# A change to a kernel

A Trainium2 kernel in Tile. Each change is traced through the code before it is run; then its result is given, and at the end why.

## The inputs

From the reference program:

~~~python
D_MODEL = 1024
BATCH = 1
SEQ = 512
DEPTH = 4
DEC_BATCH = 8
DEC_SEQ = 1
PAST_LEN = 512
PAGE_SIZE = 128
N_MIXERS = 3
N_A = (DEPTH + 2) // 3
N_B = (DEPTH + 1) // 3
N_C = DEPTH // 3
NSA_HEADS = 16
NSA_KV_HEADS = 4
NSA_GROUP = NSA_HEADS // NSA_KV_HEADS
HEAD_DIM = D_MODEL // NSA_HEADS
Q_WIDTH = NSA_HEADS * HEAD_DIM
KV_WIDTH = NSA_KV_HEADS * HEAD_DIM
NSA_IN = Q_WIDTH + 6 * KV_WIDTH + 3 * NSA_HEADS
CMP_LEN = 32
CMP_STRIDE = 16
SLC_BLOCK = 64
TOP_N = 16
WINDOW = 512
Q_BLOCK = 128
FORCE_BONUS = 1e3
ATTN_SCALE = HEAD_DIM ** -0.5
NEG_INF = -1e30
GMLP_WIDTH = D_MODEL
GMLP_GROUPS = 8
GMLP_GROUP_DIM = GMLP_WIDTH // GMLP_GROUPS
GMLP_CHUNK = 128
HGRN_EXPAND = 128
HGRN_HEADS = D_MODEL // HGRN_EXPAND
HGRN_DK = HGRN_EXPAND
HGRN_DV = D_MODEL // HGRN_HEADS
HGRN_WIDTH = HGRN_HEADS * HGRN_DK
HGRN_CHUNK = 64
FFN_HIDDEN = ((8 * D_MODEL + 3 * 256 - 1) // (3 * 256)) * 256
DEEPNORM_ALPHA = (2 * DEPTH) ** 0.25
DEEPNORM_BETA = (8 * DEPTH) ** -0.25
~~~

The reference program's inputs, by name, type and shape:

~~~text
x_prompt: float32 [1, 512, 1024]
x_sample: float32 [8, 1, 1024]
cache_cmp_kv: float32 [2, 40, 128, 2, 4, 64]
cache_slc_kv: float32 [2, 40, 128, 2, 4, 64]
cache_win_kv: float32 [2, 8, 512, 2, 4, 64]
state_hgrn: float32 [1, 8, 8, 128, 128]
page_table: int32 [8, 4]
ln_gain: float32 [4, 2, 1024]
ln_bias: float32 [4, 2, 1024]
ffn_w_in: float32 [4, 1024, 5632]
ffn_w_out: float32 [4, 2816, 1024]
nsa_w_in: float32 [2, 1024, 2608]
nsa_b_gate: float32 [2, 48]
nsa_w_cmp: float32 [2, 2, 32, 64, 64]
nsa_pe_cmp: float32 [2, 2, 32, 64]
nsa_w_out: float32 [2, 1024, 1024]
gmlp_w_in: float32 [1, 1024, 2048]
gmlp_b_in: float32 [1, 2048]
gmlp_ln_v: float32 [1, 2, 1024]
gmlp_w_sp: float32 [1, 8, 128, 128]
gmlp_b_sp: float32 [1, 8, 128]
gmlp_w_out: float32 [1, 1024, 1024]
hgrn_w_in: float32 [1, 1024, 4096]
hgrn_lb_logits: float32 [4, 1024]
hgrn_norm_gain: float32 [1, 128]
hgrn_w_out: float32 [1, 1024, 1024]
~~~

## The kernel

This version passes the check below. Parts that the changes do not touch are left out, as marked.

~~~python
from contextlib import ExitStack
import concourse.bass as bass
import concourse.tile as tile
from concourse import mybir
from concourse._compat import with_exitstack
FT = mybir.dt.float32
FR = mybir.dt.float32r
I32 = mybir.dt.int32
AF = mybir.ActivationFunctionType
OP = mybir.AluOpType
AX = mybir.AxisListType
DEPTH = 4
TP, TS = 512, 8
T = TP + TS
HS = ((0, 256), (256, 520))
ALPHA = (2 * DEPTH) ** 0.25
EPS = 1e-5
CH = (8, 7, 7)
PLAIN = 3
NFF = sum(CH)
SLOTS = 39
WM, WV = 3, 0
HORD, HF, HW, BUILD, SW0, SWAIT, HRATE, EARLY = (0, 1, 2, 3), 6, 1, 3, 0, 8, 2, 6
LAG, PVLAG, DEFER = 2, 3, 1
RATE, RATE2, CRATE, STEPS = 4, 4, 1, 1
CWAIT, EWAIT, AHEAD, QWAIT = 8, 5, 5, 2
LN_EXP, SIGMOID, GELU, SILU = 6, 2, 10, 18
FACTORS = ("A11", "S2", "S1", "A12", "S3", "S4", "A22")
SUMS = {4: "S1", 5: "S2", 6: "S3"}
HALF = T // 2
def chain(*gs):
    for g in gs:
        yield from g
def alternate(*gs):
    live = list(gs)
    while live:
        for x in list(live):
            try:
                next(x)
                yield
            except StopIteration:
                live.remove(x)
def wait(n):
    for _ in range(n):
        yield
def step(g, n):
    for _ in range(n):
        next(g, None)
def run(g):
    for _ in g:
        pass
class Weights:
    def __init__(self, net):
        self.net, self.nc = net, net.nc
        self.items, self.raw, self.ready, self.sums = [], {}, {}, {}
        self.steps, self.pos = [], {}
        self.nd = self.n = 0
        self.rawn, self.ahead = 3, 5
        self.sub = (None, None)
    def plan(self, aps):
        i0 = len(self.items)
        for ap in aps:
            i = len(self.items)
            self.items.append((ap,))
            for p in range(-(-ap.shape[1] // 512)):
                self.add((i, p), lambda i=i, p=p: self.part(i, p))
        return list(range(i0, len(self.items)))
    def plan_pairs(self, pairs):
        i0 = len(self.items)
        for n, pair in enumerate(pairs):
            i = len(self.items)
            self.items.append(pair)
            for q, name in enumerate(FACTORS):
                early = SUMS.get(q) if n + 1 < len(pairs) else None
                def step(i=i, q=q, name=name, early=early, first=n == 0):
                    if q == 0:
                        for x in ("S1", "S2", "S3", "S4") if first else ("S4",):
                            self.sum(i, x)
                    self.factor(i, name)
                    if early:
                        self.sum(i + 1, early)
                self.add((i, name), step)
        return list(range(i0, len(self.items)))
    def add(self, key, f):
        self.pos[key] = len(self.steps)
        self.steps.append((key, f))
    def dma(self):
        ts = []
        for ap in self.items[self.nd]:
            t = self.net.flat(FT)
            self.nc.sync.dma_start(t[:, :ap.shape[1]], ap)
            ts.append(t)
        self.raw[self.nd] = ts
        self.nd += 1
    def taken(self, i):
        while self.nd <= i:
            self.dma()
        return self.raw[i]
    def split(self, key, src, eng):
        n = src.shape[1]
        t = self.net.flat(FR)
        h, l = t[:, :n], t[:, 512:512 + n]
        self.nc.scalar.copy(h, src)
        (eng or self.nc.vector).tensor_sub(l, src, h.bitcast(FT))
        self.ready[key] = h, l
    def part(self, i, p):
        n = self.items[i][0].shape[1]
        self.split((i, p), self.taken(i)[0][:, 512 * p:min(n, 512 * p + 512)], self.sub[p])
    def quarter(self, i, r, c):
        return self.taken(i)[r][:, 512 * c:512 * c + 512]
    def sum(self, i, name):
        q = lambda r, c: self.quarter(i, r - 1, c - 1)
        t = self.sums[i, name] = self.net.fsum()
        g = self.nc.gpsimd
        if name == "S1":
            g.tensor_add(t, q(2, 1), q(2, 2))
        elif name == "S2":
            g.tensor_sub(t, self.sums[i, "S1"], q(1, 1))
        elif name == "S3":
            g.tensor_sub(t, q(1, 1), q(2, 1))
        else:
            g.tensor_sub(t, q(1, 2), self.sums[i, "S2"])
    def factor(self, i, name):
        if name[0] == "A":
            src = self.quarter(i, int(name[1]) - 1, int(name[2]) - 1)
        else:
            src = self.sums.pop((i, name))
        self.split((i, name), src, None)
    def need(self, *key):
        lim = min(len(self.steps), self.pos[key] + 1 + self.ahead)
        while self.n < lim:
            self.steps[self.n][1]()
            self.n += 1
        last = self.steps[lim - 1][0][0]
        while self.nd < len(self.items) and self.nd <= last + self.rawn:
            if sum(len(x) for x in self.items[last + 1:self.nd + 1]) > self.rawn:
                break
            self.dma()
        return self.ready[key]
class Split:
    def __init__(self, net):
        self.net, self.h, self.l = net, {}, {}
        self.pend = {}
    def pair(self, j):
        if j not in self.h:
            self.h[j], self.l[j] = self.net.slot(FR), self.net.slot(FR)
        return self.h[j], self.l[j]
    def put(self, k, c0, c1, src):
        h, l = self.pair(k // 2)
        self.net.split(h[:, k % 2, c0:c1], l[:, k % 2, c0:c1], src)
    def put2(self, j, c0, c1, src):
        h, l = self.pair(j)
        self.net.split(h[:, :, c0:c1], l[:, :, c0:c1], src)
    def get(self, k, c0, c1):
        for i in (c0, -k):
            if i in self.pend:
                run(self.pend.pop(i))
        return self.h[k // 2][:, k % 2, c0:c1], self.l[k // 2][:, k % 2, c0:c1]
class Net:
    def __init__(self, ctx, tc, a):
        self.tc, self.nc, self.a = tc, tc.nc, a
        self.cp = ctx.enter_context(tc.tile_pool(name="cp", bufs=1))
        self.gp = ctx.enter_context(tc.tile_pool(name="gp", bufs=SLOTS))
        self.sm = ctx.enter_context(tc.tile_pool(name="sm", bufs=2))
        self.rp = self.sm
        self.pp = ctx.enter_context(tc.tile_pool(name="pp", bufs=8, space=bass.MemoryType.PSUM))
        self.W = Weights(self)
        self.x = self.cp.tile([128, 8, T], FT, name="x")
        self.X = Split(self)
        self.par = []
        self.tab, self.regs, self.later, self.bound = None, {}, [], None
    def ps(self):
        return self.pp.tile([128, 512], FT, name="ps", tag="ps")
    def slot(self, dt=FT):
        return self.gp.tile([128, 2, 528], dt, name="g", tag="g")
    def flat(self, dt=FT):
        return self.slot(dt).rearrange("p a b -> p (a b)")
    def small(self, name, n, bufs=1, dt=FT):
        return self.sm.tile([128, n], dt, name=name, tag=name, bufs=bufs)
    def row(self):
        return self.rp.tile([128, 264], FT, name="row", tag="row", bufs=8)
    def setup(self):
# ... lines 183 to 190 left out
        self.ones = self.cp.tile([128, 128], FT, name="ones")
        nc.gpsimd.memset(self.ones, 1.0 / 1024)
        self.ones8 = self.cp.tile([128, 128], FT, name="ones8")
        nc.gpsimd.memset(self.ones8, 1.0 / 128)
        self.eps = self.cp.tile([128, 1], FT, name="eps")
        nc.gpsimd.memset(self.eps, EPS)
        self.ident = self.cp.tile([128, 128], FT, name="ident")
        nc.scalar.dma_start(self.ident, a["ident"])
        gb = self.cp.tile([128, 9, 2, 8], FT, name="lngb")
        nc.scalar.dma_start(gb, a["ln_gb"])
        self.gb = gb
        self.gn = self.cp.tile([128, 9, 8], FT, name="lngn")
        nc.gpsimd.tensor_scalar(self.gn, gb[:, :, 0, :], -0.5, None, op0=OP.mult)
        self.ptt = self.cp.tile([1, 32], I32, name="ptt")
        nc.scalar.dma_start(self.ptt, a["page_table"].rearrange("a b -> (a b)")[None, :])
        for j in range(4):
            self.X.put2(j, 0, c, self.xpair(j, 0, c))
        def rest():
            for j in range(4):
                self.X.put2(j, c, T, self.xpair(j, c, T))
                yield
        self.X.pend[c] = self.spawn(rest(), 0.5)
    def split(self, h, l, src):
        self.nc.scalar.copy(h, src)
        self.nc.vector.tensor_sub(l, src, h.bitcast(FT))
    def spawn(self, g, rate=1.0):
        self.par.append([g, rate, 0.0])
        return g
    def flush(self):
        while self.later:
            self.later.pop(0)()
    def tick(self):
        self.flush()
        for x in list(self.par):
            x[2] += x[1]
            while x[2] >= 1:
                x[2] -= 1
                try:
                    next(x[0])
                except StopIteration:
                    self.par.remove(x)
                    break
    def drain(self):
        while self.par:
            self.tick()
    def mm(self, unit, nk, R, half, ks=None, p=None):
        nc = self.nc
        c0, c1 = HS[half]
# ... lines 239 to 241 left out
        for k in ks or range(nk):
            H, L = self.W.need(unit, k // 4)
            s = slice(k % 4 * 128, k % 4 * 128 + 128)
            a, b = R.get(k, c0, c1)
            nc.tensor.matmul(p[:, :n], H[:, s], a, start=k == 0, stop=False)
            nc.tensor.matmul(p[:, :n], L[:, s], a, start=False, stop=False)
            nc.tensor.matmul(p[:, :n], H[:, s], b, start=False, stop=k == nk - 1)
            if k % 2:
                self.tick()
        return p
    @staticmethod
    def order(n, first, last):
        o = [(i, 0) for i in range(first)] + [(i, 1) for i in range(first)]
        for i in range(first, n - last):
            o += [(i, 0), (i, 1)]
        return o + [(i, 0) for i in range(n - last, n)] + [(i, 1) for i in range(n - last, n)]
    def ln(self, cols, li, sums, pair, X=None, out=None, direct=False):
        nc = self.nc
        late = []
        def rest():
            l, x, h = late.pop(0)
            nc.vector.tensor_sub(l, x, h.bitcast(FT))
        c0, c1 = cols
        n = c1 - c0
        yield from wait(WM)
        pm = self.ps()
        nc.tensor.matmul(pm[:, :n], self.ones, sums[:, :n], start=True, stop=True)
        yield
        q, sq = [], []
        for j in range(4):
            xs = pair(j, c0, c1)
            if j % 2 == 0:
                sq.append(self.flat()[:, :4 * n].rearrange("p (b t) -> p b t", b=4))
            nc.vector.tensor_sub(xs, xs, pm[:, None, :n].to_broadcast([128, 2, n]))
            nc.scalar.activation(sq[-1][:, 2 * (j % 2):2 * (j % 2) + 2], xs, AF.Square)
            if j % 2:
                yield
        for j in range(2):
            if direct:
                q += [sq[j][:, i] for i in range(4)]
            else:
                q.append(self.row()[:, :n])
                nc.vector.tensor_reduce(q[-1], sq[j].rearrange("p b t -> p t b"), op=OP.add, axis=AX.X)
            yield
        yield from wait(WV)
        pv = self.ps()
        for i, r in enumerate(q):
            nc.tensor.matmul(pv[:, :n], self.ones, r, start=i == 0, stop=i == len(q) - 1)
        y = self.row()[:, :n]
        yield
# ... lines 292 to 294 left out
        for j in range(4):
            xs = pair(j, c0, c1)
            nc.vector.tensor_mul(xs, xs, y[:, None, :].to_broadcast([128, 2, n]))
            hl = X.pair(j) if X is not None else None
            for k in (0, 1):
                g, b = (t[:, li, 2 * j + k:2 * j + k + 1] for t in (self.gn, self.gb[:, :, 1]))
                if X is not None:
                    nc.scalar.activation(hl[0][:, k, c0:c1], xs[:, k], AF.Identity, scale=g, bias=b)
                if X is None and k == 0:
                    nc.scalar.activation(xs[:, k], xs[:, k], AF.Identity, scale=g, bias=b)
                else:
                    nc.gpsimd.tensor_scalar(xs[:, k], xs[:, k], g, b, op0=OP.mult, op1=OP.add)
            if X is not None:
                late.append((hl[1][:, :, c0:c1], xs, hl[0][:, :, c0:c1]))
            elif out is not None:
                out(j, c0, c1, xs)
            if len(late) > 1:
                rest()
            yield
        while late:
            rest()
            yield
    def table(self, i):
        nc = self.nc
        if self.tab != i:
            self.tab = i
            nc.scalar.add_instruction(mybir.InstLoadActFuncSet(
                act_func_set_id=i, name=nc.get_next_instruction_name(), engine=mybir.EngineType.Activation))
    def guess(self, ys, vs):
        self.table(LN_EXP)
        for y, v in zip(ys, vs):
            self.nc.scalar.activation(y, v, AF.Ln, bias=self.eps[:, 0:1])
        for y in ys:
            self.nc.scalar.activation(y, y, AF.Exp, scale=-0.5)
    def newton(self, ys, vs):
        nc = self.nc
        ws = [self.row()[:, :y.shape[1]] for y in ys]
        for w, y, v in zip(ws, ys, vs):
            nc.vector.scalar_tensor_tensor(w, v, EPS, y, op0=OP.add, op1=OP.mult)
        for w, y in zip(ws, ys):
            nc.vector.tensor_mul(w, w, y)
        for w, y in zip(ws, ys):
            nc.vector.scalar_tensor_tensor(y, w, -3.0, y, op0=OP.add, op1=OP.mult)
    def xpair(self, j, c0, c1):
        return self.x[:, 2 * j:2 * j + 2, c0:c1]
    def add_sum(self, sums, m, blk, prev, n):
        s = sums[:, :n]
        if m == 1:
            self.nc.gpsimd.tensor_add(s, prev, blk)
        elif m > 1:
            (self.nc.vector if m == 7 else self.nc.gpsimd).tensor_add(s, s, blk)
    def out_proj(self, units, nk, R, scale, li, first=0, last=7, final=False, early=0):
        nc = self.nc
        X = Split(self)
        out = None
        if final:
            out = lambda j, c0, c1, xs: nc.sync.dma_start(self.a["yT"][:, 2 * j:2 * j + 2, c0:c1], xs)
        if li is not None:
            sums = [self.row() for h in range(2)]
        order = self.order(8, first, min(last, 8 - first) if li is not None else 0)
        ps = [self.mm(units[m], nk, R, h, range(nk - 1)) for m, h in order[:early]]
        for i, (m, h) in enumerate(order):
            p = self.mm(units[m], nk, R, h, [nk - 1], ps[i]) if i < early else self.mm(units[m], nk, R, h)
            c0, c1 = HS[h]
            n = c1 - c0
            xs = self.x[:, m, c0:c1]
            if scale is not None:
                nc.vector.scalar_tensor_tensor(xs, xs, scale, p[:, :n], op0=OP.mult, op1=OP.add)
            else:
                nc.vector.tensor_add(xs, xs, p[:, :n])
            if li is not None:
                self.add_sum(sums[h], m, xs, self.x[:, 0, c0:c1], n)
                if m == 7:
                    X.pend[c0] = self.spawn(self.ln((c0, c1), li, sums[h], self.xpair, None if final else X, out,
                                                    final and h == 1))
        if li is not None:
            self.X = X
    def plan_ffn(self, layer):
        a = self.a
        u, j0 = [], 0
        f = lambda ap: ap.rearrange("p k c -> p (k c)")
        for c, n in enumerate(CH):
            pairs = [tuple(f(a["ffn_in"][layer, j, s]) for s in range(2)) for j in range(j0, j0 + n)]
            m = PLAIN if c == 0 else 0
            u.append((self.W.plan([x for pair in pairs[:m] for x in pair]), self.W.plan_pairs(pairs[m:])))
            u.append(self.W.plan([f(a["ffn_out"][layer, m, :, j0:j0 + n]) for m in range(8)]))
            j0 += n
        return u
    def fsum(self):
        return self.fp.tile([128, HALF * 2], FT, name="fsum", tag="fsum", bufs=5)[:, :512]
    def right(self, X, B):
        nc = self.nc
        x = lambda r, c, j: self.x[:, 4 * r - 4 + 2 * j:4 * r - 2 + 2 * j, HALF * (c - 1):HALF * c]
        for n in ("T1", "T2", "T3", "T4"):
            B[n] = [self.flat(FR)[:, :4 * HALF].rearrange("p (k t) -> p k t", k=4) for _ in range(2)]
        for j in range(2):
            t = {}
            for n, o, p, q in (("T1", nc.vector, x(1, 2, j), x(1, 1, j)), ("T2", nc.vector, x(2, 2, j), "T1"),
                               ("T3", nc.gpsimd, x(2, 2, j), x(1, 2, j)), ("T4", nc.gpsimd, "T2", x(2, 1, j))):
                t[n] = self.fp.tile([128, HALF * 2], FT, name="fsum", tag="fsum", bufs=5).rearrange(
                    "p (k t) -> p k t", k=2)
                o.tensor_sub(t[n], t.get(p, p) if isinstance(p, str) else p, t[q] if isinstance(q, str) else q)
                self.split(B[n][0][:, 2 * j:2 * j + 2], B[n][1][:, 2 * j:2 * j + 2], t[n])
                yield
        for r, c in ((1, 1), (2, 1), (2, 2)):
            B[f"B{r}{c}"] = r, c
    def factor(self, X, B, name, k):
        if name[0] == "T":
            return B[name][0][:, k], B[name][1][:, k]
        r, c = int(name[1]), int(name[2])
        k += 4 * r - 4
        s = slice(HALF * (c - 1), HALF * c)
        return X.h[k // 2][:, k % 2, s], X.l[k // 2][:, k % 2, s]
    def prod(self, u, left, X, B, name, p, start=True):
        nc = self.nc
        H, L = self.W.need(u, left)
        p = p[:, :HALF]
        for k in range(4):
            s = slice(k * 128, k * 128 + 128)
            a, b = self.factor(X, B, name, k)
            nc.tensor.matmul(p, H[:, s], a, start=start and k == 0, stop=False, skip_group_check=True)
            nc.tensor.matmul(p, L[:, s], a, start=False, stop=False, skip_group_check=True)
            nc.tensor.matmul(p, H[:, s], b, start=False, stop=k == 3, skip_group_check=True)
            if k % 2:
                self.tick()
    def frow(self):
        return self.fp.tile([128, HALF], FT, name="frow", tag="frow", bufs=7)
    def gated(self, u, X, B, out, last):
        nc = self.nc
        a, b, c, d = (None,) * 4
        prod = lambda left, right, p, start=True: self.prod(u, left, X, B, right, p, start)
        a = self.ps()
        prod("A11", "B11", a)
        s1, u2, s5, g0, u3, c21 = [self.frow() for _ in range(6)]
        nc.scalar.copy(s1, a[:, :HALF])
        out()
        b = self.ps()
        prod("S2", "T2", b)
        nc.vector.tensor_add(u2, s1, b[:, :HALF])
        c = self.ps()
        prod("S1", "T1", c)
        nc.scalar.copy(s5, c[:, :HALF])
        prod("A12", "B21", a, False)
        self.table(SILU)
        nc.scalar.activation(g0, a[:, :HALF], AF.Silu)
        prod("S3", "T3", b, False)
        nc.vector.tensor_add(u3, s1, b[:, :HALF])
        nc.gpsimd.tensor_add(s5, s5, u3)
        prod("S4", "B22", c, False)
        nc.vector.tensor_add(u2, u2, c[:, :HALF])
        self.table(SILU)
        nc.scalar.activation(u2, u2, AF.Silu)
        nc.gpsimd.tensor_mul(u2, u2, s5)
        d = self.ps()
        prod("A22", "T4", d)
        nc.vector.tensor_sub(c21, u3, d[:, :HALF])
        (nc.vector if last else nc.gpsimd).tensor_mul(g0, g0, c21)
        return u2, g0
    def ffn(self, layer, u):
        nc = self.nc
        X = self.X
        if layer == 1:
            self.spawn(self.bounds())
        with self.tc.tile_pool(name="fp", bufs=1) as self.fp:
            self.ffn_body(layer, u, X)
    def ffn_body(self, layer, u, X):
        nc = self.nc
        B = {}
        right = None
        for c, n in enumerate(CH):
            hid = Split(self)
            plain, pairs = u[2 * c]
            m = len(plain) // 2
            for j, h in self.order(m, m, 0):
                c0, c1 = HS[h]
                w = c1 - c0
                pg = self.mm(plain[2 * j], 8, X, h)
                if h == 1 and right is None:
                    right = self.spawn(self.right(X, B), 1)
                pu = self.mm(plain[2 * j + 1], 8, X, h)
                g = self.row()[:, :w]
                self.table(SILU)
                nc.scalar.activation(g, pg[:, :w], AF.Silu)
                nc.vector.tensor_mul(g, g, pu[:, :w])
                hid.put(j, c0, c1, g)
            if right is not None:
                run(right)
            late = []
            def out():
                while late:
                    late.pop(0)()
            for j, pair in enumerate(pairs):
                last = j == len(pairs) - 1
                y1, y0 = self.gated(pair, X, B, out, last)
                late.append(lambda j=m + j, y=y1: hid.put(j, HALF, T, y))
                late.append(lambda j=m + j, y=y0: hid.put(j, 0, HALF, y))
            out()
            end = c == len(CH) - 1
            self.out_proj(u[2 * c + 1], n, hid, ALPHA if c == 0 else None, 2 * layer + 1 if end else None,
                          final=end and layer == DEPTH - 1)
    def plan_gmlp(self, layer):
        a = self.a
        f = lambda ap: ap.rearrange("p k c -> p (k c)")
        self.gm = {}
        return (self.W.plan([f(a["gmlp_in"][m]) for m in list(range(8, 16)) + list(range(8))]),
                self.W.plan([f(a["gmlp_out"][m]) for m in range(8)]))
    def gmlp(self, layer, plan):
        nc, a = self.nc, self.a
        u_in, u_out = plan
        X = self.X
        bin_ = self.small("gbin", 16)
        nc.scalar.dma_start(bin_, a["gmlp_bin"])
        wT = self.flat()[:, :1024].rearrange("p (h t) -> p h t", h=8)
        nc.scalar.dma_start(wT, a["gmlp_spT"])
        bsp = self.flat()[:, :1024].rearrange("p (h t) -> p h t", h=8)
        nc.scalar.dma_start(bsp, a["gmlp_bsp"].to_broadcast([128, 8, 128]))
        w00 = self.small("w00", 8)
        nc.scalar.dma_start(w00, a["gmlp_sp00"].to_broadcast([128, 8]))
        nc.gpsimd.affine_select(wT, wT, pattern=[[0, 8], [1, 128]], base=0, channel_multiplier=-1,
                                compare_op=OP.is_ge, fill=0.0)
        V = [self.slot() for _ in range(4)]
        U = [self.slot() for _ in range(4)]
        O = Split(self)
        sums = [self.row() for h in range(2)]
        def vout(j, c0, c1, xs):
            if c1 == T:
                nc.sync.dma_start(a["gv"][:, 2 * j:2 * j + 2, :], xs[:, :, TP - c0:T - c0])
        vpair = lambda j, c0, c1: V[j][:, :, c0:c1]
        norms = []
        for m, h in self.order(8, 6, 2):
            c0, c1 = HS[h]
            p = self.mm(u_in[m], 8, X, h)
            vs = V[m // 2][:, m % 2, c0:c1]
            self.table(GELU)
            nc.scalar.activation(vs, p[:, :c1 - c0], AF.Gelu, bias=bin_[:, 8 + m:9 + m])
            self.add_sum(sums[h], m, vs, V[0][:, 0, c0:c1], c1 - c0)
            if m == 7:
                norms.append(self.spawn(self.ln(HS[h], 8, sums[h], vpair, out=vout)))
        ready = set()
        def spatial():
# ... lines 535 to 537 left out
            for g in range(9):
                if g < 8:
# ... lines 540 to 547 left out
                    nc.vector.tensor_scalar(w[:, 512:520], v[:, 512:520], w00[:, g:g + 1], bsp[:, g, 0:1],
                                            op0=OP.mult, op1=OP.add)
                    ws[g] = vt, w
                    yield
                if g > 0:
                    vt, w = ws[g - 1]
                    pm = self.ps()
                    for c in range(4):
                        s = slice(c * 128, c * 128 + 128)
                        nc.tensor.matmul(pm[:, s], vt[:, s], wT[:, g - 1, :], start=True, stop=True)
                    nc.vector.tensor_add(w[:, :512].rearrange("p (c t) -> p c t", c=4),
                                         pm.rearrange("p (c t) -> p c t", c=4),
                                         bsp[:, None, g - 1, :].to_broadcast([128, 4, 128]))
                    while g - 1 not in ready:
                        yield
                    us = U[(g - 1) // 2][:, (g - 1) % 2, :520]
                    nc.vector.tensor_mul(us, us, w)
                    O.put(g - 1, 0, T, us)
                    yield
        for m, h in self.order(8, 0, 0):
            c0, c1 = HS[h]
            p = self.mm(u_in[8 + m], 8, X, h)
            self.table(GELU)
            nc.scalar.activation(U[m // 2][:, m % 2, c0:c1], p[:, :c1 - c0], AF.Gelu, bias=bin_[:, m:m + 1])
            if h == 1:
                ready.add(m)
            if m == 2 and h == 0:
                sp = self.spawn(spatial())
        run(sp)
        self.out_proj(u_out, 8, O, ALPHA, 2 * layer)
    def plan_hgrn(self, layer):
        a = self.a
        f = lambda ap: ap.rearrange("p k c -> p (k c)")
        return (self.W.plan([f(a["hgrn_in"][8 * b + h]) for h in range(8) for b in HORD]),
                self.W.plan([f(a["hgrn_out"][m]) for m in range(8)]))
    def bounds(self):
        nc, a = self.nc, self.a
        lg = self.small("hlg", 32).rearrange("p (l h) -> p l h", l=4)
        nc.scalar.dma_start(lg, a["hgrn_lb"])
        ht = self.small("hlt", 32).rearrange("p (l h) -> p l h", l=4)
        lb, oml = ht[:, 0], ht[:, 1]
        gain = self.small("hgain", 2)
        nc.scalar.dma_start(gain[:, 0:1], a["hgrn_gain"])
        t = ht[:, 2]
        yield from wait(40)
        nc.vector.tensor_scalar(gain[:, 1:2], gain[:, 0:1], -0.5, None, op0=OP.mult)
        nc.vector.tensor_max(t, lg[:, 0], lg[:, 1])
        nc.vector.tensor_max(t, t, lg[:, 2])
        nc.vector.tensor_max(t, t, lg[:, 3])
        nc.vector.tensor_sub(lg, lg, t[:, None, :].to_broadcast([128, 4, 8]))
        self.table(LN_EXP)
        nc.scalar.activation(lg, lg, AF.Exp)
        nc.vector.tensor_add(lb, lg[:, 1], lg[:, 2])
        nc.vector.tensor_add(t, lg[:, 0], lg[:, 3])
        nc.vector.tensor_add(t, t, lb)
        nc.vector.reciprocal(t, t)
        nc.vector.tensor_mul(lb, lb, t)
        nc.vector.tensor_scalar(oml, lb, -1.0, 1.0, op0=OP.mult, op1=OP.add)
        self.bound = ht, gain
    def hgrn(self, layer, plan):
        nc, a = self.nc, self.a
        u_in, u_out = plan
        X = self.X
# ... lines 611 to 620 left out
        attn, qs = self.slot(), self.small("hqs", 104)
        nc.gpsimd.memset(attn, 0.0)
        nc.gpsimd.memset(qs, 0.0)
        zero = self.flat()
        nc.gpsimd.memset(zero, 0.0)
        vd, kT = self.flat(FR), self.small("hkt", 256, dt=FR)
        nc.gpsimd.tensor_copy(vd, zero)
        nc.gpsimd.tensor_copy(kT, zero[:, :256])
        vd = vd[:, :1024].rearrange("p (b t) -> p b t", b=8)
        O = Split(self)
        c4 = lambda ap: ap.rearrange("p (c t) -> p c t", c=4)
        sl = lambda c: slice(c * 128, c * 128 + 128)
        def sample(h, QK, FV, G, S0):
            yield from wait(SW0)
            pt = self.ps()
            nc.tensor.transpose(pt[:8, :128], QK[:, 1, 512:520], self.ident)
            nc.tensor.transpose(pt[:8, 128:256], FV[:, 1, 512:520], self.ident)
            nc.gpsimd.tensor_mul(S0, S0, FV[:, 0, 512:520, None].to_broadcast([128, 8, 128]))
            yield
            nc.scalar.copy(kT[:8], pt[:8, :256])
# ... lines 641 to 644 left out
            for r, s in ((64, 0), (32, 64), (0, 0)):
                nc.gpsimd.tensor_mul(vd[r:r + 8], m8[s:s + 8, :, None].to_broadcast([8, 8, 128]),
                                     kT[s:s + 8, None, 128:].bitcast(FT).to_broadcast([8, 8, 128]))
            yield from wait(SWAIT)
            for i in range(2):
                pp = self.ps()
                nc.tensor.matmul(pp, kT[:, :128], vd[:, 4 * i:4 * i + 4, :], start=True, stop=True)
                nc.vector.tensor_add(S0[:, 4 * i:4 * i + 4], S0[:, 4 * i:4 * i + 4], c4(pp))
                yield
# ... lines 654 to 656 left out
            for b in range(8):
                nc.tensor.matmul(ps[:, b:b + 96], S0[:, b], qs[:, b:b + 96], start=True, stop=True)
            yield
            nc.scalar.copy(G[:, 1, 512:520], ps[:, :8])
        def head(h, QK, FV, G, smp):
            f, v, sg, o = FV[:, 0], FV[:, 1], G[:, 0], G[:, 1]
            at = c4(attn[:, h % 2, :512])
            ZB = self.slot()
            B, off = [f[:, :512]], 0
            cur, P = {0: QK}, {}
            def build(i):
# ... lines 668 to 675 left out
                def halves(t, o0, s0):
                    ap = t[:, 0]
                    return bass.AP(tensor=ap.tensor, offset=ap.offset + o0,
                                   ap=[ap.ap[0], [s0, 2], [2 * w, n], [1, w]])
# ... lines 680 to 684 left out
                nc.vector.tensor_mul(nB, b[:, 0], b[:, 1])
                B.append(nB)
                return n
            def odd(ap, i):
                if i == 0:
                    return ap.rearrange("p c (n w) -> p c n w", n=1)
                return ap.rearrange("p c (n b w) -> p c n b w", b=2, w=2 ** (i - 1))[:, :, :, 1]
            def level(i):
                p = P[i] = self.ps()
                qk = cur[i]
                for c in range(4):
                    nc.tensor.matmul(p[:, sl(c)], qk[:, 1, sl(c)], qk[:, 0, sl(c)], start=True, stop=True)
            def put(i):
                out = odd(at, i)
                m = odd(mask[:, i:i + 1, :], i)[:, 0, None].to_broadcast(list(out.shape))
                nc.vector.copy_predicated(out, m, odd(c4(P.pop(i)), i))
            yield from wait(HW)
            for i in range(1, BUILD):
                off += build(i)
                yield
            for i in range(8):
# ... lines 706 to 708 left out
                if i > 1:
                    put(i - 2)
                    cur.pop(i - 2)
                yield
            put(6)
            qk = cur[8]
            pv, pk = self.ps(), self.ps()
# ... lines 716 to 719 left out
            yield
            put(7)
            VK = self.slot()
            vt, kt = VK[:, 0], VK[:, 1]
# ... lines 724 to 727 left out
            for c in range(4):
                nc.tensor.matmul(pz[:, sl(c)], kt[:, sl(c)], vt[:, sl(c)], start=True, stop=True)
            yield
            Z = c4(ZB[:, 0, :512])
            nc.vector.tensor_copy(Z[:, 0], pz[:, :128])
            for c in range(1, 4):
                nc.vector.scalar_tensor_tensor(Z[:, c], Z[:, c - 1], B[-1][:, c:c + 1], pz[:, sl(c)],
                                               op0=OP.mult, op1=OP.add)
            nc.sync.dma_start(a["hp"][h], Z[:, 3])
            yield from wait(3)
# ... lines 738 to 800 left out
    def plan_nsa(self, layer):
        a, j = self.a, layer // 3
        f = lambda ap: ap.rearrange("p k c -> p (k c)")
        return (self.W.plan([f(a["nsa_in"][j, m]) for m in range(21)]),
                self.W.plan([f(a["nsa_out"][j, m]) for m in range(8)]))
    def page(self, i, dst, src):
        if i not in self.regs:
            self.regs[i] = self.nc.sync.value_load(self.ptt[0:1, i:i + 1], min_val=0, max_val=src.shape[0] - 1)
        self.nc.sync.dma_start(dst, src[bass.DynSlice(self.regs[i], 1)])
    def nsa(self, layer, plan):
# ... lines 811 to 813 left out
        X = self.X
        self.W.rawn, self.W.ahead = 2, 3
        sm = self.sm
        ctx = ExitStack()
        self.sm = ctx.enter_context(self.tc.tile_pool(name="np", bufs=2))
# ... lines 819 to 827 left out
        WC = [self.flat()[:, :1024].rearrange("p (l c) -> p l c", l=8) for _ in range(2)]
        kcS = self.sm.tile([128, 2, 2, 9, 32], FT, name="kcS", tag="kcS", bufs=1)
# ... lines 830 to 836 left out
        VC = KV[:, 512:1024].rearrange("p (g c) -> p g c", g=4)
        KN = self.sm.tile([128, 2, 2, 2, 8], FT, name="KN", tag="KN", bufs=1)
        Qd = self.sm.tile([128, 2, 8, 16], FT, name="Qd", tag="Qd", bufs=1)
        nc.gpsimd.memset(Qd, 0.0)
        gt = self.sm.tile([128, 4, 48], FT, name="gt", tag="gt", bufs=1)
# ... lines 842 to 844 left out
        Q, K, V, F = {}, {}, {}, {}
        SG = self.slot()
        sg = SG[:, 0]
        def gates():
# ... lines 849 to 851 left out
            M = SG[:48, 1, :128].rearrange("p (b h) -> p b h", b=8)
# ... lines 853 to 876 left out
        def compress():
            yield from wait(12)
            cm = self.sm.tile([128, 17, 128], FT, name="cm", tag="cm", bufs=1)
# ... lines 880 to 897 left out
            for g in range(4):
                r, o = g % 2 * 64, 64 - g % 2 * 64
                kc = kcS[r:r + 64, 0, g // 2, 8, :31]
                H, L = KV[:, 64 * g:64 * g + 31], KV[:, 64 * g + 32:64 * g + 63]
# ... lines 902 to 915 left out
            for b in range(8):
                cm = self.sm.tile([128, 17, 128], FT, name="cm", tag="cm", bufs=1)
# ... lines 918 to 923 left out
        def attend():
            D, pv, due = {}, [], []
            def defer(f):
                due.append([DEFER, f])
            def flush():
                for x in list(due):
                    if x[0] == 0:
                        x[1]()
                        due.remove(x)
                    x[0] -= 1
            def values(g):
                V[g] = self.slot(FR)
                for br in (1, 2):
                    p = self.ps()
                    kf = F.pop((g, br))
                    for b in range(4):
                        nc.tensor.transpose(p[:, b * 128:b * 128 + 128], kf[:, b * 128:b * 128 + 128], self.ident)
                    v = c4(V[g][:, br - 1, :512])
                    nc.scalar.copy(v[:, :, :64], c4(p)[:, :, 64:])
                    defer(lambda p=p, v=v: nc.vector.tensor_sub(v[:, :, 64:], c4(p)[:, :, 64:], v[:, :, :64].bitcast(FT)))
                    yield
            def scores_cmp(g, qb):
# ... lines 946 to 953 left out
                P = self.slot()
# ... lines 955 to 972 left out
            def scores(g, qb, br):
# ... lines 974 to 978 left out
                for i in range(4):
# ... lines 980 to 983 left out
                    P = Ps[i // 2][:, i % 2, :n]
# ... lines 985 to 992 left out
                for i in range(4):
                    P = Ps[i // 2][:, i % 2, :n]
# ... lines 995 to 1001 left out
            def mix(g, qb, br):
# ... lines 1003 to 1013 left out
                for kb in range(qb + 1):
# ... lines 1015 to 1018 left out
                    PT = self.slot(FR)
# ... lines 1020 to 1022 left out
                    yield from products(PVLAG)
            def products(lag):
                while len(pv) > lag:
                    v, PT, start, stop, g, qb = pv.pop(0)
                    if start:
                        D["o"] = self.ps()
                    o = D["o"]
                    for s in range(2):
                        nc.tensor.matmul(o, v, PT[:, s, :512], start=start and s == 0, stop=stop and s == 1)
                    if lag == 0:
                        yield
                    if stop:
                        yield
                        t = self.flat()[:64, :512]
                        nc.scalar.copy(t, o[64:])
                        w = lambda ap, e: ap.rearrange("p (i e t) -> p i e t", i=2, e=2)[:, :, e]
                        for e in range(2):
                            nc.vector.tensor_add(oT[g][64 * e:64 * e + 64, :, qb * 128:qb * 128 + 128],
                                                 w(o[:64], e), w(t, e))
                        if (g, qb) == (3, 1):
                            done.add("half")
                yield
            late = []
            for g, qb, br in [(g, qb, br) for g in range(4) for qb in range(4) for br in range(3)]:
# ... lines 1047 to 1055 left out
                for _ in alternate(cur[0], chain(*cur[1:])):
                    flush()
                    yield
            for m in late + [wait(DEFER), products(0)]:
                for _ in m:
                    flush()
                    yield
        def sample():
# ... lines 1064 to 1067 left out
            O = self.ps()
            first = [True]
            def acc(out, l, r, stop=False):
                nc.tensor.matmul(out, l, r, start=first[0], stop=stop)
                first[0] = False
            def soft(P, n, br):
                st = self.small("sst", 4, bufs=2)
                nc.vector.tensor_reduce(st[:, 0:1], P[:, :n], op=OP.min, axis=AX.X)
                yield
                self.table(LN_EXP)
                nc.scalar.activation(P[:, :n], P[:, :n], AF.Exp, bias=st[:, 0:1], scale=-1.0, accum_out=st[:, 1:2])
                yield
                nc.vector.reciprocal(st[:, 1:2], st[:, 1:2])
                nc.vector.tensor_mul(st[:, 1:2], st[:, 1:2], g3[:, br:br + 1])
                nc.vector.tensor_scalar(P[:, :n], P[:, :n], st[:, 1:2], None, op0=OP.mult)
                yield
# ... lines 1084 to 1097 left out
            def begin(br):
                S = self.ps()
# ... lines 1100 to 1114 left out
                PP = self.slot()
# ... lines 1116 to 1128 left out
            def end(br):
                P, w = D.pop(br)
                values = rows(br, 1)
                PT = self.flat()[:, :1024].rearrange("p (n b c) -> p n b c", n=4, b=8)
# ... lines 1133 to 1153 left out
            def comp():
                S = self.ps()
# ... lines 1156 to 1163 left out
                PP, VT = self.slot(), self.slot()
# ... lines 1165 to 1182 left out
            def comp_end():
                VT = D.pop(0)
                for n in range(2):
                    acc(O[:, :256], VT[:, 1, n * 128:n * 128 + 128], VT[:, 0, n * 256:n * 256 + 256], stop=n == 1)
                yield
            D = {}
# ... lines 1189 to 1210 left out
        def evac(m, h, p):
# ... lines 1212 to 1222 left out
            if u < 3:
# ... lines 1224 to 1235 left out
                if u:
                    H, L = K[g, u][:, 0], K[g, u][:, 1]
                    s = slice(c0, c0 + pn)
                    nc.scalar.copy(H[:64, s], p[:64, :pn])
                    def rest():
                        nc.vector.tensor_copy(H[64:, s], p[:64, :pn])
                        nc.vector.tensor_sub(L[:64, s], kf[:64, s], H[:64, s].bitcast(FT))
                        nc.vector.tensor_sub(L[64:, s], kf[:64, s], H[:64, s].bitcast(FT))
                        if h == 1:
                            for kv in range(2):
                                nc.vector.tensor_copy(KN[r:r + 64, u - 1, kv, g // 2],
                                                      kf[64 * kv:64 * kv + 64, 512:520])
# ... lines 1248 to 1256 left out
                def rest():
                    for e in range(2):
                        nc.vector.scalar_tensor_tensor(q[side(1 - e), e, c0:c0 + pn], p[side(e), :pn], -0.125,
                                                       q[side(e), e, c0:c0 + pn].bitcast(FT),
                                                       op0=OP.mult, op1=OP.subtract)
                        if h == 1:
                            nc.vector.tensor_scalar(Qd[r:r + 64, g // 2, :, 4 * g + 2 * i + e],
                                                    p[side(e), TP - c0:T - c0], -0.125, None, op0=OP.mult)
                    if h == 1 and i == 1:
                        done.add(g)
# ... lines 1267 to 1283 left out
        O = Split(self)
        def put(half):
            c0, c1 = HS[half]
            for g in range(4):
                O.put2(g, c0, c1, oT[g][:, :, c0:c1])
            yield
        run(put(0))
        O.pend[HS[1][0]] = self.spawn(chain(alternate(att, fill), put(1)), RATE2)
        self.W.rawn, self.W.ahead = 2, 3
        self.out_proj(u_out, 8, O, ALPHA, 2 * layer, first=8)
        self.sm = sm
        self.W.rawn, self.W.ahead = 3, 5
        self.W.sub = (None, None)
        ctx.close()
PHASES = [("nsa", 0), ("ffn", 0), ("gmlp", 1), ("ffn", 1), ("hgrn", 2), ("ffn", 2), ("nsa", 3), ("ffn", 3)]
@with_exitstack
def body(ctx, tc, a, phases=PHASES):
    net = Net(ctx, tc, a)
    ctx.enter_context(tc.manual_schedule())
    plans = [getattr(net, "plan_" + ph[0])(ph[1]) for ph in phases]
    net.setup()
    for ph, pl in zip(phases, plans):
        getattr(net, ph[0])(ph[1], pl)
    net.drain()
    if phases[-1] != PHASES[-1]:
        tc.nc.sync.dma_start(a["yT"], net.x)
def constants(np):
    p = np.arange(128)
    s, t = p[:, None], p[None]
    big = lambda m: np.where(m, 1e30, 0.0)
    levels = [s == t] + [(s // (2 * w) == t // (2 * w)) & (s % (2 * w) < w) & (t % (2 * w) >= w)
                         for w in (1, 2, 4, 8, 16, 32, 64)]
    c, q = np.arange(32)[None, None], np.arange(4)[None, :, None]
    cmp_mask = big((c == 31) | (16 * c + 31 > q * 128 + p[:, None, None])).reshape(128, 128)
    cst = [np.zeros((128, 384)), big(t > s), cmp_mask, s >= 31, s // 16 == np.arange(8)[None],
           s % 16 // 4 == np.arange(4)[None], s // 16 == np.arange(3)[None], s % 16 == np.arange(16)[None]]
    return {"ident": np.eye(128, dtype=np.float32), "hmask": np.stack(levels, 1).astype(np.float32),
            "nsa_cst": np.concatenate([x.astype(np.float32) for x in cst], 1)}
# ... lines 1322 to 1360 left out
    def key_value(c):
        k, v = c[..., 0, :, :], c[..., 1, :, :]
        sh, nd = k.shape[:-3], len(k.shape) - 3
        k = k.reshape(sh + (128, 2, 2, 64)).transpose(tuple(range(nd)) + (nd + 2, nd + 3, nd + 1, nd))
        return np.stack([k.reshape(sh + (128, 256)), v.reshape(sh + (128, 256))], 1)
# ... lines 1366 to 1369 left out
OUTS = {"yT": (128, 8, T), "kv": (2, 12, 128, T), "gv": (128, 8, TS), "hp": (8, 128, 128), "hs": (TS, 8, 128, 128)}
def results(r):
    y = r["yT"].transpose(2, 1, 0).reshape(T, 1024)
    kv = r["kv"].reshape(2, 3, 4, 2, 64, T).transpose(1, 0, 5, 3, 2, 4)
    pages = [x[:, :TP].reshape(2, 4, 128, 2, 4, 64) for x in kv[:2]]
    new = [x[:, TP:].reshape(2, TS, 1, 2, 4, 64) for x in kv]
    out = (y[:TP].reshape(1, TP, 1024), y[TP:].reshape(TS, 1, 1024), pages[0], new[0], pages[1], new[1],
           kv[2][:, :TP].reshape(2, 1, TP, 2, 4, 64), new[2],
           r["gv"].transpose(2, 1, 0).reshape(1, TS, 1, 1024), r["hp"].reshape(1, 1, 8, 128, 128),
           r["hs"].reshape(1, TS, 8, 128, 128))
    return out
def kernel(**inputs):
# ... lines 1382 to 1386 left out
    for name, x in arrays.items():
        args[name] = nc.dram_tensor(name, x.shape, mybir.dt.from_np(x.dtype), kind="ExternalInput").ap()
    for name, shape in OUTS.items():
        args[name] = nc.dram_tensor(name, shape, FT, kind="ExternalOutput").ap()
# ... lines 1391 to 1395 left out
~~~

## The check

Each version is built for the chip and then run in the instruction-level simulator with its race detector on. The run must end, and the outputs must be finite and agree with the reference within bounds. A version can fail by a data race, a semaphore race, a deadlock, NaN or inf, wrong values, a read of memory that it has not written, or a refusal by the build. The simulator fills memory that was never written with NaN and refuses most reads of bytes that still belong to an earlier tile. Tile gives a tile its slot at its first write; tiles of one tag take their slots in the order in which the code first writes them, while other ready work may be reordered; a deadlock over slots is found when the kernel is built.

## Change 1, to the kernel above

~~~diff
--- before.py
+++ after.py
@@ -25,8 +25,9 @@
 RATE, RATE2, CRATE, STEPS = 4, 4, 1, 1
 CWAIT, EWAIT, AHEAD, QWAIT = 8, 5, 5, 2
 LN_EXP, SIGMOID, GELU, SILU = 6, 2, 10, 18
-FACTORS = ("A11", "S2", "S1", "A12", "S3", "S4", "A22")
-SUMS = {4: "S1", 5: "S2", 6: "S3"}
+PRODUCTS = (("A11", "B11", 0), ("S1", "T1", 1), ("S2", "T2", 3), ("A12", "B21", 4), ("S4", "B22", 5),
+            ("S3", "T3", 6), ("A22", "T4", 9))
+SUMLEAD = 4
 HALF = T // 2
 def chain(*gs):
     for g in gs:
@@ -49,37 +50,39 @@
 def run(g):
     for _ in g:
         pass
+def products(n):
+    o = [(7 * i + PRODUCTS[q][2], i, q) for i in range(n) for q in range(7)]
+    return [(i, q) for _, i, q in sorted(o)]
 class Weights:
     def __init__(self, net):
         self.net, self.nc = net, net.nc
         self.items, self.raw, self.ready, self.sums = [], {}, {}, {}
-        self.steps, self.pos = [], {}
+        self.steps, self.pos, self.first, self.early = [], {}, [], {}
         self.nd = self.n = 0
         self.rawn, self.ahead = 3, 5
         self.sub = (None, None)
+        self.lag, self.subs = False, []
     def plan(self, aps):
         i0 = len(self.items)
         for ap in aps:
             i = len(self.items)
             self.items.append((ap,))
+            self.first.append(len(self.steps))
             for p in range(-(-ap.shape[1] // 512)):
                 self.add((i, p), lambda i=i, p=p: self.part(i, p))
         return list(range(i0, len(self.items)))
     def plan_pairs(self, pairs):
         i0 = len(self.items)
-        for n, pair in enumerate(pairs):
-            i = len(self.items)
-            self.items.append(pair)
-            for q, name in enumerate(FACTORS):
-                early = SUMS.get(q) if n + 1 < len(pairs) else None
-                def step(i=i, q=q, name=name, early=early, first=n == 0):
-                    if q == 0:
-                        for x in ("S1", "S2", "S3", "S4") if first else ("S4",):
-                            self.sum(i, x)
-                    self.factor(i, name)
-                    if early:
-                        self.sum(i + 1, early)
-                self.add((i, name), step)
+        self.items += pairs
+        for n, q in products(len(pairs)):
+            key = i0 + n, PRODUCTS[q][0]
+            self.add(key, lambda key=key: self.factor(*key))
+        for i in range(i0, len(self.items)):
+            for x in ("S1", "S2", "S4", "S3"):
+                at = self.pos[i, x] - SUMLEAD
+                self.early.setdefault(at, []).append((i, x))
+                if x == "S1":
+                    self.first.append(at)
         return list(range(i0, len(self.items)))
     def add(self, key, f):
         self.pos[key] = len(self.steps)
@@ -101,8 +104,14 @@
         t = self.net.flat(FR)
         h, l = t[:, :n], t[:, 512:512 + n]
         self.nc.scalar.copy(h, src)
-        (eng or self.nc.vector).tensor_sub(l, src, h.bitcast(FT))
+        self.flush()
+        self.subs.append(lambda: (eng or self.nc.vector).tensor_sub(l, src, h.bitcast(FT)))
+        if not self.lag:
+            self.flush()
         self.ready[key] = h, l
+    def flush(self):
+        while self.subs:
+            self.subs.pop(0)()
     def part(self, i, p):
         n = self.items[i][0].shape[1]
         self.split((i, p), self.taken(i)[0][:, 512 * p:min(n, 512 * p + 512)], self.sub[p])
@@ -124,17 +133,16 @@
         if name[0] == "A":
             src = self.quarter(i, int(name[1]) - 1, int(name[2]) - 1)
         else:
-            src = self.sums.pop((i, name))
+            src = self.sums[i, name]
         self.split((i, name), src, None)
     def need(self, *key):
         lim = min(len(self.steps), self.pos[key] + 1 + self.ahead)
         while self.n < lim:
+            for x in self.early.pop(self.n, ()):
+                self.sum(*x)
             self.steps[self.n][1]()
             self.n += 1
-        last = self.steps[lim - 1][0][0]
-        while self.nd < len(self.items) and self.nd <= last + self.rawn:
-            if sum(len(x) for x in self.items[last + 1:self.nd + 1]) > self.rawn:
-                break
+        while self.nd < len(self.items) and self.first[self.nd] < lim + 2 * self.rawn:
             self.dma()
         return self.ready[key]
 class Split:
@@ -390,7 +398,7 @@
         for j in range(2):
             t = {}
             for n, o, p, q in (("T1", nc.vector, x(1, 2, j), x(1, 1, j)), ("T2", nc.vector, x(2, 2, j), "T1"),
-                               ("T3", nc.gpsimd, x(2, 2, j), x(1, 2, j)), ("T4", nc.gpsimd, "T2", x(2, 1, j))):
+                               ("T3", nc.gpsimd, x(2, 2, j), x(1, 2, j)), ("T4", nc.gpsimd, x(2, 1, j), "T2")):
                 t[n] = self.fp.tile([128, HALF * 2], FT, name="fsum", tag="fsum", bufs=5).rearrange(
                     "p (k t) -> p k t", k=2)
                 o.tensor_sub(t[n], t.get(p, p) if isinstance(p, str) else p, t[q] if isinstance(q, str) else q)
@@ -408,7 +416,6 @@
     def prod(self, u, left, X, B, name, p, start=True):
         nc = self.nc
         H, L = self.W.need(u, left)
-        p = p[:, :HALF]
         for k in range(4):
             s = slice(k * 128, k * 128 + 128)
             a, b = self.factor(X, B, name, k)
@@ -419,44 +426,64 @@
                 self.tick()
     def frow(self):
         return self.fp.tile([128, HALF], FT, name="frow", tag="frow", bufs=7)
-    def gated(self, u, X, B, out, last):
+    def gated(self, units, X, B, hid, j0):
         nc = self.nc
-        a, b, c, d = (None,) * 4
-        prod = lambda left, right, p, start=True: self.prod(u, left, X, B, right, p, start)
-        a = self.ps()
-        prod("A11", "B11", a)
-        s1, u2, s5, g0, u3, c21 = [self.frow() for _ in range(6)]
-        nc.scalar.copy(s1, a[:, :HALF])
-        out()
-        b = self.ps()
-        prod("S2", "T2", b)
-        nc.vector.tensor_add(u2, s1, b[:, :HALF])
-        c = self.ps()
-        prod("S1", "T1", c)
-        nc.scalar.copy(s5, c[:, :HALF])
-        prod("A12", "B21", a, False)
-        self.table(SILU)
-        nc.scalar.activation(g0, a[:, :HALF], AF.Silu)
-        prod("S3", "T3", b, False)
-        nc.vector.tensor_add(u3, s1, b[:, :HALF])
-        nc.gpsimd.tensor_add(s5, s5, u3)
-        prod("S4", "B22", c, False)
-        nc.vector.tensor_add(u2, u2, c[:, :HALF])
-        self.table(SILU)
-        nc.scalar.activation(u2, u2, AF.Silu)
-        nc.gpsimd.tensor_mul(u2, u2, s5)
-        d = self.ps()
-        prod("A22", "T4", d)
-        nc.vector.tensor_sub(c21, u3, d[:, :HALF])
-        (nc.vector if last else nc.gpsimd).tensor_mul(g0, g0, c21)
-        return u2, g0
+        st = [{} for _ in units]
+        due = []
+        def defer(n, f):
+            while len(due) < n:
+                due.append([])
+            due[n - 1].append(f)
+        def run_due():
+            for f in due.pop(0) if due else ():
+                f()
+        def silu(t):
+            self.table(SILU)
+            nc.scalar.activation(t, t, AF.Silu)
+        def put(n, j, c, y):
+            c0, c1 = c * HALF, c * HALF + HALF
+            h, l = (t[:, j % 2, c0:c1] for t in hid.pair(j // 2))
+            defer(n, lambda: nc.scalar.copy(h, y))
+            defer(n + 1, lambda: nc.vector.tensor_sub(l, y, h.bitcast(FT)))
+        for i, q in products(len(units)):
+            left, right, _ = PRODUCTS[q]
+            s, j, last = st[i], j0 + i, i == len(units) - 1
+            bank = "xyxzyxx"[q]
+            new = bank not in s
+            if new:
+                s[bank] = self.ps()
+            p = s[bank][:, :HALF]
+            self.prod(units[i], left, X, B, right, p, new)
+            run_due()
+            if q in (0, 1, 2, 5):
+                s[q] = self.frow()
+                nc.scalar.copy(s[q], p)
+            eng = nc.vector if last else nc.gpsimd
+            if q == 3:
+                nc.vector.tensor_add(s[0], s[0], p)
+                defer(1, lambda t=s[0]: silu(t))
+            elif q == 4:
+                nc.vector.tensor_add(s[2], s[2], p)
+                defer(1, lambda t=s[2]: silu(t))
+            elif q == 5:
+                defer(1, lambda s=s, e=eng: e.tensor_add(s[1], s[1], s[5]))
+                defer(2, lambda s=s, e=eng: e.tensor_mul(s[1], s[1], s[2]))
+                put(3, j, 1, s[1])
+            elif q == 6:
+                nc.vector.tensor_mul(s[0], s[0], p)
+                put(1, j, 0, s[0])
+        while due:
+            run_due()
     def ffn(self, layer, u):
         nc = self.nc
         X = self.X
         if layer == 1:
             self.spawn(self.bounds())
         with self.tc.tile_pool(name="fp", bufs=1) as self.fp:
+            self.W.lag, self.W.rawn = True, 4
             self.ffn_body(layer, u, X)
+            self.W.flush()
+            self.W.lag, self.W.rawn = False, 3
     def ffn_body(self, layer, u, X):
         nc = self.nc
         B = {}
@@ -479,16 +506,7 @@
                 hid.put(j, c0, c1, g)
             if right is not None:
                 run(right)
-            late = []
-            def out():
-                while late:
-                    late.pop(0)()
-            for j, pair in enumerate(pairs):
-                last = j == len(pairs) - 1
-                y1, y0 = self.gated(pair, X, B, out, last)
-                late.append(lambda j=m + j, y=y1: hid.put(j, HALF, T, y))
-                late.append(lambda j=m + j, y=y0: hid.put(j, 0, HALF, y))
-            out()
+            self.gated(pairs, X, B, hid, m)
             end = c == len(CH) - 1
             self.out_proj(u[2 * c + 1], n, hid, ALPHA if c == 0 else None, 2 * layer + 1 if end else None,
                           final=end and layer == DEPTH - 1)
~~~

### Trace

1. Diff hunk by hunk.
- `PRODUCTS`, `SUMLEAD` and `products(n)`: a new interleaved order of the seven products, overlapping two pairs.
- `Weights.__init__`: `first`, `early`, `lag`, `subs`.
- `plan`/`plan_pairs`: record `first` per item, sums keyed by step.
- `Weights.split`: the subtraction for `l` goes to `subs`, with a new `Weights.flush`.
- `factor`: sums are no longer popped.
- `need`: issues early sums, then DMAs by `first[nd] < lim + 2 * rawn`. Touches tags `g` and `fsum`.
- `right`: the sign of T4.
- `prod`: takes an already cut `p`.
- `gated`: banks x, y, z, `frow` tiles, a `due` list, writes into `hid`.
- `ffn`: `lag` True with `rawn` 4 around `ffn_body`, then flush and reset.

2. Order. Sorting 7i+offset gives (0,0)(0,1)(0,2)(0,3)(0,4)(0,5)(1,0)(1,1)(0,6)(1,2)... Relative to the group's first step, S1 of pair i≥1 sits at 7i, S2 at 7i+2, S4 at 7i+4, S3 at 7i+5 and A22 at 7i+8. Sums go out four steps earlier: 7i-4, 7i-2, 7i, 7i+1. S2 reads S1's sum and S4 reads S2's, and both are issued before. For pair 0 the leads are -3, -2, 0, +1. Could a sum be issued before pool `fp` opens? The previous phase reaches at most five steps into this one, while the earliest sum is at 12-3=9. It cannot.

3. Arithmetic. Banks "xyxzyxx": x holds A11·B11 (copied to s[0]), then + S2·T2 (s[2]), then + S3·T3 (s[5]), then + A22·T4. y holds S1·T1 (s[1]), then + S4·B22. z holds A12·B21. So s[0]+z = C11. s[2]+y = U2+S1T1+S4B22, the old `u2`. s[1]+s[5] equals the old `s5`. With T4 = x(2,1)-T2, the last x equals u3 minus the old product, which is c21. All four results match.

4. Accumulation bits: only the first product in a bank passes `start` True, and each `ps()` tile is one whole bank. The Trainium skill's PSUM page says `first_mm` clears one bank's bits, so other groups are untouched. ScalarE's copies in between leave the bits alone. Two pairs hold at most 3+3 of eight banks.

5. `due`. After (0,5): slot 1 add, slot 2 mul, slot 3 copy, slot 4 sub. They run at (1,0), (1,1), (0,6) and (1,2). The silu of s[0] queued at q=3 runs at q=4; that of s[2] queued at q=4 runs in `run_due` of q=5, ahead of the mul. Both precede their readers. Lambdas bind `t`, `s`, `e` by default argument, and `put` has its own frame. `frow`: at (1,1) pair 0 holds at most four and pair 1 two, six of seven. `while due` empties the list before `out_proj`, so every `hid` half is written. GpSimd operands are all SBUF.

6. `fsum`, five buffers. At step 7i+1, S1 (its sub flushes in this step), S2, S4 and S3 are live: four. While `right` runs after the step at base+4, S3's sum and S4's sum (pending sub) are held, leaving three. T1 is free once T2 is formed and its split is done, so T4 finds a slot. This fits under allocation from a free pool.

7. Slots of tag `g`, 39. The tightest place looks like the plain section of c=0. After the half-0 pass `lim` is base+5. DMAs go while first < base+13: pair 0 at -3, pair 1 at 3, pair 2 at 10, so six raws. Factors base..base+4 make five. X holds 8, `hid` 4. The T tiles are first written during `pu` of (0,1), at its four ticks. By the fourth tick units 0 and 1 have no further readers, so eight plain tiles remain: 8+4+6+5+8+8 = 39. It just fits, and the releases come from matmuls already issued. In steady gated work: 8+8+8+6 raws+6 factors = 36. Around `ffn_out` of c=0, with seven raws and seven factors: 38. No shortage follows.

8. The deferred subtraction. Is `l` always written, in trace order, before `need` hands it out? `split` emits the h copy, calls `self.flush()` for the previous sub, and appends its own; with `lag` True it stays in `subs`. Normally `need` has run steps up to pos+5, so the only pending sub belongs to step lim-1, five beyond the key. That margin holds for a first and a middle trip, and at phase changes the next phase supplies further steps.

9. The last trip lacks that margin. `lim = min(len(self.steps), ...)`. The last planned phase is ("ffn", 3), and its last plan is `ffn_out` for c=2: eight items of 7·128 = 896 columns, two parts each. With N steps, the last is step N-1, key (unit 7, part 1). It runs when the key at N-6 is requested. Its h is copied to t[:, :384], while its sub for t[:, 512:896] sits in `subs`. Every later `need` finds self.n == N, so no `split` follows.

10. Does anything else empty `subs`? `Net.tick` calls `Net.flush`, which drains `self.later`, another list. `Net.split`, used by `Split.put`, does not touch the weights. The only remaining call is `self.W.flush()` in `ffn`, after `self.ffn_body(layer, u, X)`. Inside that body, `out_proj` runs `mm(units[7], 7, ...)` for halves 0 and 1; at k=4,5,6 it fetches `H, L = self.W.need(unit, 1)` and issues `matmul(p[:, :n], L[:, s], a, ...)`. L then has no writer in the trace. The flush emits it only after these matmuls.

11. What those bytes are: a `g` slot reused many times, whose new tile has been written only in its h half by `copy(h, src)`. The l columns are unwritten by this tile and hold an earlier tile's bytes. Tile derives its dependencies from writes already traced, so the later sub becomes a write after a read and cannot serve the matmul. No schedule repairs this.

12. Lines of `setup`, `mm` and the nsa/hgrn bodies are partly left out; nothing in the verdict rests on them. Slot and buffer counts are tight but fit. The certain fault is the read of unit 7's low part before its subtraction is issued, at the end of the last feed-forward layer. The forecast is a refused read of bytes that this tile never wrote.

Verdict before the run: it reads memory that it has not written, or goes out of bounds (chance of passing: 6 in 100).

### Result

The version read memory that it had not written, or went out of bounds.

~~~text
RuntimeError: Attempt to read data for sbuf tensor g_34333 (id: 3245) accessed memory that's potentially conflicting with
  - g_29603 (line 183, id: 2755)
  - g_29963 (line 183, id: 2784)
~~~

## Trying a fix

Steps 9 to 11 found it: `g_34333` (id 3245) is likely unit 7's last part, read before its subtraction; `g_29603` and `g_29963` (ids 2755, 2784) are earlier owners of those bytes. `need` must flush once the final step has run, because no later `split` will.

~~~diff
--- before.py
+++ after.py
@@ -143,4 +143,6 @@
             self.steps[self.n][1]()
             self.n += 1
+        if self.n == len(self.steps):
+            self.flush()
         while self.nd < len(self.items) and self.first[self.nd] < lim + 2 * self.rawn:
             self.dma()
~~~

The last subtraction now enters the trace right after its copy, while the requested key is still five steps behind, so unit 7's L has its writer before every matmul. All earlier pending subtractions keep their lag and their five-step margin. No tile is added, so the counts of `g`, `fsum` and `frow` stay. The remaining risk is a second fault that this read hid, such as a race or a value out of bounds. Chance of passing: 90 in 100.

The patched version passed the check.

The run confirms that the early flush removes the refused read and that no second fault was hidden behind it; it does not show which tile held the message's name (the patched version was not run on a chip). The patch cures the fault, giving up only the last part's lag. "`need` must flush" is too strong: a flush in `out_proj` just before unit 7's first `mm` would also serve, since the last step has run by then, while unit 5 was being multiplied. No other printed place needs mending.

## Why change 1 failed

The deciding rule, that most reads of bytes still belonging to an earlier tile are refused, comes from the check. Before the change, `split` issued the subtraction at once, so each low part had its writer before `need` returned it. The code settles that a chip would be harmed (not run): the multiplication would take stale low parts, since the write is issued after its readers.

The trace in hindsight. The forecast was right, and steps 8 to 10 decided it. Recounted: the last part has 896 - 512 = 384 columns, is made when the key at N-6 is requested, and is read at k = 4, 5, 6. The orders 7i, 7i+2, 7i+4, 7i+5, the plain-section sum 39 and the four live `fsum` tiles also recount.

Two details are false, and neither touches the verdict. Step 6 says that the sums of S3 and S4 alone are held while `right` runs, leaving three `fsum` buffers. Pair 1's S1 sum is issued at base+7-4 = base+3, before `lim` = base+5, so three are held and two are left. Two suffice, because T1's buffer is free for T3 once T2 is formed and T1 is split, and T3's serves T4 once T3 is split; T2's cannot, because T4 reads T2. Step 2 puts A22 at 7i+8, but for the last pair of a group no later pair is interleaved and it sits at 7i+6.

Step 7's total of 38 around `ffn_out` was stated without its derivation. The patched version, with the same allocations, passed, which settles that doubt as well as those over `frow`, the banks and the sign of T4. Step 12 named left-out lines and rested nothing on them. Why the message lists exactly two older tiles remains unexplained.

To carry over. When a change holds a write back until the next item is processed, trace the last item of the whole plan, where the look-ahead is clipped. Find the call that issues its write, and check that it comes before the first reader in trace order.
